# A change to a kernel

A Trainium2 kernel in raw Bass. Each change is traced through the code before it is run; then its result is given, and at the end why.

## The inputs

From the reference program:

~~~python
D_MODEL = 1024
BATCH = 1
SEQ = 256
DEPTH = 2
CHUNK = 64
Q_BLOCK = 128
HEAD_DIM = 64
EPS = 1e-6
ROPE_THETA = 500000.0
ROPE_DIMS = HEAD_DIM // 4
A_HEADS = 4
A_VDIM = 2 * HEAD_DIM
B_HEADS = 8
B_LEFT_CHUNKS = 8
B_BAND = (B_LEFT_CHUNKS + 1) * CHUNK
REL_CLIP = 128
C_HEADS = 8
BRANCH_WIDTH = 512
N_BRANCH = 3
PEER_HEADS = 8
N_KEYS = 128
N_EXPERTS = N_KEYS * N_KEYS
PEER_QDIM = 256
PEER_HALF = PEER_QDIM // 2
PEER_TOPK = 16
PEER_TOKEN_BLOCK = 128
A_QK_W = A_HEADS * 2 * HEAD_DIM
A_V_W = A_HEADS * A_VDIM
B_W = B_HEADS * HEAD_DIM
C_W = C_HEADS * HEAD_DIM
GATE_W = N_BRANCH * D_MODEL
SPLIT_SIZES = (A_QK_W, A_QK_W, A_V_W, B_W, B_W, B_W, C_W, C_W, C_W, GATE_W)
SPLIT_POINTS = tuple(int(v) for v in np.cumsum(SPLIT_SIZES)[:-1])
IN_COLS = sum(SPLIT_SIZES)
kernel_name = 'hybrid_diff_band_stickbreak_peer'
_drawn_inputs = setup_inputs
def setup_inputs(seed: int = 0) -> dict:
    key = jax.random.key(seed)
    ks = jax.random.split(key, 20)
    nrm = lambda k, shape, sc: jax.random.normal(k, shape, jnp.float32) * sc
    gain = lambda k, shape: 1.0 + 0.02 * jax.random.normal(k, shape, jnp.float32)
    return {
        'x': nrm(ks[0], (BATCH, SEQ, D_MODEL), 1.0),
        'norm1_g': gain(ks[1], (DEPTH, D_MODEL)),
        'w_in': nrm(ks[2], (DEPTH, D_MODEL, IN_COLS), D_MODEL ** -0.5),
        'a_qnorm_g': gain(ks[3], (DEPTH, HEAD_DIM)),
        'a_knorm_g': gain(ks[4], (DEPTH, HEAD_DIM)),
        'lam_q1': nrm(ks[5], (DEPTH, HEAD_DIM), 0.1),
        'lam_k1': nrm(ks[6], (DEPTH, HEAD_DIM), 0.1),
        'lam_q2': nrm(ks[7], (DEPTH, HEAD_DIM), 0.1),
        'lam_k2': nrm(ks[8], (DEPTH, HEAD_DIM), 0.1),
        'a_subln_g': gain(ks[9], (DEPTH, A_VDIM)),
        'b_qnorm_g': gain(ks[10], (DEPTH, HEAD_DIM)),
        'b_knorm_g': gain(ks[11], (DEPTH, HEAD_DIM)),
        'b_rel_bias': nrm(ks[12], (DEPTH, B_HEADS, 2 * REL_CLIP + 1), 0.1),
        'w_branch': nrm(ks[13], (DEPTH, N_BRANCH, BRANCH_WIDTH, D_MODEL), BRANCH_WIDTH ** -0.5),
        'w_out': nrm(ks[14], (DEPTH, D_MODEL, D_MODEL), D_MODEL ** -0.5),
        'norm2_g': gain(ks[15], (DEPTH, D_MODEL)),
        'peer_wq': nrm(ks[16], (DEPTH, D_MODEL, PEER_HEADS * PEER_QDIM), D_MODEL ** -0.5),
        'peer_subkeys': nrm(ks[17], (DEPTH, 2, PEER_HEADS, N_KEYS, PEER_HALF), PEER_HALF ** -0.5),
        'peer_u': nrm(ks[18], (DEPTH, N_EXPERTS, D_MODEL), D_MODEL ** -0.5),
        'peer_v': nrm(ks[19], (DEPTH, N_EXPERTS, D_MODEL), PEER_HEADS ** -0.5),
    }
def setup_inputs(seed=0):
    import zlib
    import numpy as np
    out = dict(_drawn_inputs(seed))
    spreads = {}
    factors = {'b_qnorm_g': 4.161, 'b_knorm_g': 4.197}
    for name, (base, spread) in spreads.items():
        noise = np.random.default_rng([zlib.crc32(name.encode()), seed]).standard_normal(out[name].shape)
        drawn = base * np.exp(spread * noise) if base else spread * noise
        out[name] = __import__('jax').numpy.asarray(drawn.astype(out[name].dtype))
    for name, factor in factors.items():
        out[name] = (out[name] * factor).astype(out[name].dtype)
    return out
~~~

## The kernel

This version passes the check below. Parts that the changes do not touch are left out, as marked.

~~~python
import math
from contextlib import ExitStack
import numpy as np
import concourse.bass as bass
from concourse import mybir
D, T, LAYERS = 1024, 256, 2
P = 128
TT = T // P
KC = D // P
HD = 64
A_HEADS, B_HEADS, C_HEADS = 4, 8, 8
PEER_HEADS, KEYS, TOPK = 8, 128, 16
REL = 128
SLOTS, SLOT = 4, 1024
N_QKV, N_GATE, N_BR, N_OUT, N_WQ = 36, 24, 12, 8, 16
N_STREAM = N_QKV + N_GATE + N_BR + N_OUT + N_WQ
PAIRS = KEYS // 2
N_LAYER = N_STREAM + 4 * PAIRS
ROUNDS = N_LAYER // SLOTS
N_USED = 27 + 12 + 6 + 8
UP_ORDER = (2, 1, 0)
EPS = 1e-6
SCALE = HD ** -0.5
NEG = -1e30
C_N1, C_N2, C_SUB, C_LAMI, C_OML, C_COS, C_SIN = 0, 8, 16, 17, 18, 19, 35
C_GAIN, C_LAM = 51, 307
N_PAR = 563
TOK, VV, QKT, GATE, YT, MRG, BIAS, SCR = 0, 6144, 9216, 15360, 21504, 24576, 26624, 28672
ROPE, LAMW, PAR, MASKS = MRG, MRG + 256, SCR + 3072, SCR + 3072 + 608
SRING, PTR, YSQ, YAN, UPT = 0, 1536, 2560, 3584, 4608
PQT, SSB, CAND, EQ, TOPV, TOPI, TOPF, BV, BP, PAB, PABF, BEST_D = (
# ... lines 32 to 34 left out
    def __init__(self, sem, per_layer, start=0):
        self.sem, self.per_layer, self.start = sem, per_layer, start
    def at(self, layer, n):
        return layer * self.per_layer + (self.start + n)
class Count:
    def __init__(self):
        self.n = 0
    def one(self, ins):
        self.n += 1
def build(nc, x_in, stream, w_u, w_v, subk, params, bias_in, out):
    F = mybir.dt.float32
    FR = mybir.dt.float32r
    U32 = mybir.dt.uint32
    ALU = mybir.AluOpType
    ACT = mybir.ActivationFunctionType
    AX = mybir.AxisListType
    ctx = ExitStack()
    with ctx:
        def sb(name, shape, dt=F):
            return ctx.enter_context(nc.sbuf_tensor(name, shape, dt))
        def sem(name):
            return ctx.enter_context(nc.semaphore(name))
        def overlay(*tensors):
            with ExitStack() as region:
                return [region.enter_context(nc.sbuf_tensor(n, shape, dt)) for n, shape, dt in tensors]
# ... lines 60 to 72 left out
        raw = sb("raw", [P, SLOTS, SLOT])
        w_hi = sb("w_hi", [P, SLOTS, SLOT], FR)
        w_lo = sb("w_lo", [P, SLOTS, SLOT], FR)
        hT_hi = sb("hT_hi", [P, KC, T], FR)
        hT_lo = sb("hT_lo", [P, KC, T], FR)
        hot_i, hot_j = overlay(("hot_i", [P, 2, 4, P], F), ("hot_j", [P, 2, 4, P], F))
        wgt_hi, wgt_lo = overlay(("wgt_hi", [P, 2, 512], FR), ("wgt_lo", [P, 2, 512], FR))
        x = sb("x", [P, TT, D])
        route, = overlay(("route", [P, 3, T], F))
        act_h = sb("act_h", [P, 2, 512])
        _, m_hi, m_lo = overlay(("at_tok", [P, TOK + 8], F), ("m_hi", [P, KC, T], FR), ("m_lo", [P, KC, T], FR))
        _, y_hi, y_lo = overlay(("at_qkt", [P, QKT], F), ("y_hi", [P, 3, 4, T], FR), ("y_lo", [P, 3, 4, T], FR))
        arena = sb("arena", [P, KEYS * T])
        ps = ctx.enter_context(nc.psum_tensor("ps", [P, 8, 512], F))
# ... lines 87 to 127 left out
        G = view(0, KEYS, T)
# ... lines 129 to 134 left out
        x_loaded = sem("x_loaded")
        w_loaded = [Signal(sem(f"w_loaded{s}"), ROUNDS * 16) for s in range(SLOTS)]
        hi_ready = Signal(sem("hi_ready"), N_LAYER, SLOTS)
        w_ready = Signal(sem("w_ready"), N_LAYER, SLOTS)
        w_used = Signal(sem("w_used"), N_USED)
        masks_ready = Signal(sem("masks_ready"), 1)
        y_split = Signal(sem("y_split"), 3)
# ... lines 142 to 198 left out
        hot_ready = Signal(sem("hot_ready"), 64)
        g_mm = Signal(sem("g_mm"), 64, 2)
        g_ready = Signal(sem("g_ready"), 64, 4)
        h_mm = Signal(sem("h_mm"), PAIRS, 2)
        gelu_ready = Signal(sem("gelu_ready"), PAIRS, 2)
        wgt_ready = Signal(sem("wgt_ready"), PAIRS, 2)
        v_mm = Signal(sem("v_mm"), PAIRS, 2)
        dve_chain, act_chain, pool_chain = sem("dve_chain"), sem("act_chain"), sem("pool_chain")
        dve_loop = sem("dve_loop")
        seen_sp, seen_dve, seen_pool, seen_pe = sem("seen_sp"), sem("seen_dve"), sem("seen_pool"), sem("seen_pe")
        stored = sem("stored")
        M_CT, M_G0, M_CZ, M_G4, M_G8, M_ABT = 18, 22, 26, 32, 36, 40
        def proj_bank(m):
            return m % 8 if m < 18 else (m - 18) % 4
        def gate_m(g):
            return (M_G0, M_G4, M_G8)[g // 4] + g % 4
        def used(n):
            if n < N_QKV:
                cb, k = n // 4, n % 4
                return (proj_mm, 2 * cb + 2) if k == 3 else (w_used, 3 * cb + k + 1)
            n -= N_QKV
            if n < N_GATE:
                return (proj_mm, gate_m(n // 2) + 1) if n % 2 else (w_used, 27 + n // 2 + 1)
            n -= N_GATE
            if n < N_BR:
                return up_mm, n + 1
            n -= N_BR
            if n < N_OUT:
                return (wout_mm, 2 * (n // 4) + 2) if n % 4 == 3 else (w_used, 39 + 3 * (n // 4) + n % 4 + 1)
            n -= N_OUT
            return (pq_mm, n // 2 + 1) if n % 2 else (w_used, 45 + n // 2 + 1)
        SCORE_BANK = (2, 6)
        def by_head(i):
            return (i % 8) // 4, i % 4
# ... lines 233 to 238 left out
        @block.sync
        def _(sp):
            sp.dma_start(x[:], x_in).then_inc(x_loaded, 16)
            def load(layer, n, slot, source):
                sp.wait_ge(w_ready.sem, w_ready.at(layer, n + 1 - SLOTS))
                sp.sem_inc(seen_sp, 1)
                sp.dma_start(raw[:, slot, :], source).then_inc(w_loaded[slot].sem, 16)
            with sp.Fori(0, LAYERS) as layer:
                with sp.Fori(0, N_STREAM // SLOTS) as r:
                    for k in range(SLOTS):
                        load(layer, r * SLOTS + k, k,
                             stream[bass.ds(layer * N_STREAM + (r * SLOTS + k), 1), :, :].rearrange(
                                 "a p n -> p (a n)"))
                def load_u(j, n, slot):
                    load(layer, n, slot, w_u[bass.ds(layer * KEYS + j, 1), :, :].rearrange("a p n -> p (a n)"))
                def load_v(j, n, slot):
                    load(layer, n, slot, w_v[bass.ds(layer, 1), :, bass.ds(j, 1), :].rearrange(
                        "a p b n -> p (a b n)"))
                for e in range(2):
                    load_u(e, N_STREAM + e, e)
                with sp.Fori(0, PAIRS - 1) as p:
                    for e in range(2):
                        load_u(p * 2 + (2 + e), p * 4 + (N_STREAM + 2 + e), 2 + e)
                    for e in range(2):
                        load_v(p * 2 + e, p * 4 + (N_STREAM + 4 + e), e)
                for e in range(2):
                    load_v(KEYS - 2 + e, N_LAYER - 2 + e, 2 + e)
            sp.wait_ge(layer_done.sem, layer_done.at(LAYERS, 0))
            sp.dma_start(out, x[:]).then_inc(stored, 16)
            sp.wait_ge(stored, 16)
        @block.gpsimd
        def _(pool):
            own = Count()
            def fill(t, value):
                own.one(nc.gpsimd.memset(t, value).then_inc(pool_chain, 1))
            fill(ident[:], 0.0)
            fill(blockmask[:], 0.0)
            fill(half_neg[:], -0.5)
            pool.wait_ge(pool_chain, own.n)
            own.one(nc.gpsimd.affine_select(out=ident[:], in_=ident[:], compare_op=ALU.not_equal, fill=1.0,
                                              base=0, pattern=[[-1, P]], channel_multiplier=1).then_inc(pool_chain, 1))
            own.one(nc.gpsimd.memset(blockmask[0:64, P + 64:2 * P], NEG).then_inc(pool_chain, 1))
            own.one(nc.gpsimd.iota(iota[:], pattern=[[1, P]], base=0, channel_multiplier=0,
                                     allow_small_or_imprecise_dtypes=True).then_inc(pool_chain, 1))
            pool.wait_ge(pool_chain, own.n)
            pool.sem_inc(constants, 1)
            pool.wait_ge(pool_chain, own.n)
            pool.sem_clear(pool_chain)
            own.n = 0
            with pool.Fori(0, LAYERS) as layer:
                pool.wait_ge(layer_done.sem, layer_done.at(layer, 0))
                pool.sem_inc(seen_pool, 1)
                for mask in (ones, strict, below):
                    own.one(nc.gpsimd.memset(mask, 1.0).then_inc(pool_chain, 1))
                pool.wait_ge(pool_chain, own.n)
                own.one(nc.gpsimd.affine_select(out=strict, in_=strict, compare_op=ALU.is_gt, fill=0.0, base=0,
                                                pattern=[[1, P]], channel_multiplier=-1).then_inc(pool_chain, 1))
                nc.gpsimd.affine_select(out=below, in_=below, compare_op=ALU.is_gt, fill=0.0, base=0,
                                        pattern=[[-1, P]], channel_multiplier=1).then_inc(masks_ready.sem, 1)
                def inverse_root(dst, src, count, wait_for, n, ready):
                    pool.wait_ge(wait_for.sem, wait_for.at(layer, n))
                    pool.sem_inc(seen_pool, 1)
                    own.one(nc.gpsimd.tensor_scalar(dst, src, 1.0 / count, EPS, ALU.mult, ALU.add).then_inc(pool_chain, 1))
                    pool.wait_ge(pool_chain, own.n)
                    nc.gpsimd.tensor_tensor(dst, dst, half_neg[:, 0:dst.shape[-1]], ALU.pow
                                            ).then_inc(ready.sem, 1)
                for t in range(TT):
                    inverse_root(rstd[:, t:t + 1], ssq[:, t:t + 1], D, squared, t + 1, rstd_ready)
                pool.wait_ge(bias_loaded.sem, bias_loaded.at(layer, 16))
                pool.sem_inc(seen_pool, 1)
                nc.gpsimd.tensor_tensor(bias[:], bias[:],
                                        blockmask[:].unsqueeze(1).broadcast_to([P, B_HEADS, 2 * P]),
                                        ALU.add).then_inc(bias_ready.sem, 1)
                for i in range(8):
                    inverse_root(qk_rs[:, i, :], qk_ss[:, i, :], HD, ss_ready, i + 1, qkrs_ready)
                for t in range(TT):
                    inverse_root(ya_rs[:, t, :], ya_ss[:, t, :], P, ya_ssr, t + 1, ya_rsr)
                for t in range(TT):
                    inverse_root(rstd[:, t:t + 1], ssq[:, t:t + 1], D, squared, TT + t + 1, rstd_ready)
                pool.wait_ge(pool_chain, own.n)
                pool.sem_clear(pool_chain)
                own.n = 0
        @block.tensor
        def _(pe):
            mm = nc.tensor.matmul
            for s in (h_mm, v_mm, g_mm):
                pe.sem_inc(s.sem, s.start)
            def product(out_, left, right, start, stop, group=False):
                mm(out_, left[0], right[0], start=start, stop=False, skip_group_check=group)
                mm(out_, left[0], right[1], start=False, stop=False, skip_group_check=group)
                return mm(out_, left[1], right[0], start=False, stop=stop, skip_group_check=group)
            pe.wait_ge(constants, 1)
            def transposes(dst, src, count):
                for q in range(count):
                    last = nc.tensor.transpose(dst[:, q * P:(q + 1) * P], src[:, q * P:(q + 1) * P], ident[:])
                return last
            with pe.Fori(0, LAYERS) as layer:
# ... lines 336 to 369 left out
                    def bank_free(t):
                        if 2 * cb + t >= 8:
                            pe.wait_ge(proj_ev.sem, proj_ev.at(layer, 2 * cb + t - 7))
                    by_token((hT_hi, hT_lo), lambda t: proj_bank(2 * cb + t), 4 * cb, proj_mm, bank_free)
                def feature_tile(m, ten, t):
                    transposes(ps[:, proj_bank(m), :], tok[:, ten, t, :], 4).then_inc(proj_mm.sem, 1)
# ... lines 376 to 378 left out
                def gate_tiles(g0):
                    for g in range(g0, g0 + 4):
                        pe.wait_ge(proj_ev.sem, proj_ev.at(layer, gate_m(g) - 3))
                        by_feature(proj_bank(gate_m(g)), N_QKV + 2 * g, proj_mm)
# ... lines 383 to 511 left out
                    last = mm(ps[:, 4 + n, :], ident[:], x[:, n // 2, (n % 2) * 512:(n % 2 + 1) * 512],
                              start=True, stop=False, skip_group_check=True)
                last.then_inc(x_parked.sem, 1)
                for t in range(TT):
                    pe.wait_ge(rt_ready.sem, rt_ready.at(layer, t + 1))
                    transposes(ps[:, t, :], rt_tok[:, t, :, :].rearrange("p a b -> p (a b)"), 3
                               ).then_inc(rtT_mm.sem, 1)
                pe.wait_ge(route_ready.sem, route_ready.at(layer, 2))
                pe.sem_inc(seen_pe, 1)
                with pe.Fori(0, T // 16) as it:
                    for b in range(4):
                        pe.wait_ge(hot_ready.sem, hot_ready.at(layer, it * 4 + (b + 1)))
                        pe.wait_ge(g_ready.sem, g_ready.at(layer, it * 4 + (b - 3)))
                        for q in range(4):
                            last = mm(ps[:, b, q * P:(q + 1) * P], hot_i[:, b % 2, q, :],
                                      hot_j[:, b % 2, q, :], start=True, stop=True)
                        last.then_inc(g_mm.sem, 1)
                def hidden(p, k, slot, n):
                    pe.wait_ge(gelu_ready.sem, gelu_ready.at(layer, p - 1))
                    for e in range(2):
                        pe.wait_ge(w_ready.sem, w_ready.at(layer, n + (e + 1)))
                        for kc in range(KC):
                            last = product(ps[:, k, e * T:(e + 1) * T],
                                           [w[:, slot + e, kc * P:(kc + 1) * P] for w in (w_hi, w_lo)],
                                           [h[:, kc, :] for h in (hT_hi, hT_lo)], start=(kc == 0), stop=(kc == KC - 1))
                    last.then_inc(h_mm.sem, 1)
                def expert_out(p, k, slot, n, final=False):
                    pe.wait_ge(wgt_ready.sem, wgt_ready.at(layer, p + 1))
                    for e in range(2):
                        pe.wait_ge(w_ready.sem, w_ready.at(layer, n + (e + 1)))
                        for t in range(TT):
                            for half in range(2):
                                last = product(ps[:, 4 + 2 * t + half, :],
                                               [w[:, k, e * T + t * P:e * T + (t + 1) * P] for w in (wgt_hi, wgt_lo)],
                                               [w[:, slot + e, half * 512:(half + 1) * 512] for w in (w_hi, w_lo)],
                                               start=False, stop=(final and e == 1), group=True)
                    last.then_inc(v_mm.sem, 1)
                def u_and_v(p, k):
                    hidden(p + 1, 1 - k, 2, p * 4 + (N_STREAM + 2))
                    expert_out(p, k, 0, p * 4 + (N_STREAM + 4))
                pe.wait_ge(g_ready.sem, g_ready.at(layer, 64))
                hidden(0, 0, 0, N_STREAM)
                u_and_v(0, 0)
                with pe.Fori(0, PAIRS // 2 - 1) as it:
                    u_and_v(it * 2 + 1, 1)
                    u_and_v(it * 2 + 2, 0)
                expert_out(PAIRS - 1, 1, 2, N_LAYER - 2, final=True)
        @block.scalar
        def _(act):
            f = nc.scalar.activation
            own = Count()
            for s in (g_ready, gelu_ready, hi_ready):
                act.sem_inc(s.sem, s.start)
            act.wait_ge(x_loaded, 16)
            act.wait_ge(constants, 1)
            with act.Fori(0, LAYERS) as layer:
# ... lines 568 to 570 left out
                act.dma_start(bias[:].rearrange("p a b -> p (a b)"),
                              bias_in[bass.ds(layer, 1), :, :].rearrange("a p n -> p (a n)")).then_inc(bias_loaded.sem, 16)
                def split(n):
                    if n < SLOTS:
                        act.wait_ge(v_mm.sem, v_mm.at(layer, n // 2 - 1))
                    else:
                        sig, count = used(n - SLOTS)
                        act.wait_ge(sig.sem, sig.at(layer, count))
                    w = w_loaded[n % SLOTS]
                    act.wait_ge(w.sem, w.at(layer, 16 * (n // SLOTS + 1)))
                    f(w_hi[:, n % SLOTS, :], raw[:, n % SLOTS, :], ACT.Copy).then_inc(hi_ready.sem, 1)
                def square_sums():
                    for t in range(TT):
                        f(nsq[:, t, :], x[:, t, :], ACT.Square, accum_out=ssq[:, t:t + 1]
                          ).then_inc(squared.sem, 1)
# ... lines 586 to 603 left out
                def take_feature_tile(m, ten, t):
                    act.wait_ge(proj_mm.sem, proj_mm.at(layer, m + 1))
                    f(qkT[:, ten, :, t * P:(t + 1) * P], ps[:, proj_bank(m), :].rearrange("p (a b) -> p a b", a=4),
                      ACT.Copy).then_inc(proj_ev.sem, 1)
# ... lines 608 to 677 left out
                    split(n + SLOTS)
                act.wait_ge(x_mid.sem, x_mid.at(layer, 4))
                square_sums()
                for n in range(N_WQ // 2):
                    if n < 6:
                        for k in range(2):
                            split(N_STREAM - N_WQ + 2 * n + k + SLOTS)
                    act.wait_ge(pq_mm.sem, pq_mm.at(layer, n + 1))
                    f(pqT[:, 2 * n:2 * n + 2, :], ps[:, 4 + n % 4, :].rearrange("p (a b) -> p a b", a=2),
                      ACT.Copy).then_inc(pq_ready.sem, 1)
                for n in range(8):
                    act.wait_ge(s_mm.sem, s_mm.at(layer, n + 1))
                    f(scores[:, n // 4, (n % 4) * 4:(n % 4) * 4 + 4, :],
                      ps[:, n, :].rearrange("p (a b) -> p a b", a=4), ACT.Copy).then_inc(s_ready.sem, 1)
                for t in range(TT):
                    act.wait_ge(best_ready.sem, best_ready.at(layer, t + 1))
                    f(bd[:, t, :], bd[:, t, :], ACT.Exp).then_inc(best_exp.sem, 1)
                    act.wait_ge(rtT_mm.sem, rtT_mm.at(layer, t + 1))
                    f(route[:, :, t * P:(t + 1) * P], ps[:, t, 0:3 * P].rearrange("p (a b) -> p a b", a=3),
                      ACT.Copy).then_inc(route_ready.sem, 1)
                with act.Fori(0, T // 16) as it:
                    for b in range(4):
                        act.wait_ge(g_mm.sem, g_mm.at(layer, it * 4 + (b + 1)))
                        f(G[:, :, bass.ds(it * 16 + b * 4, 4)],
                          ps[:, b, :].rearrange("p (t j) -> p j t", t=4), ACT.Copy
                          ).then_inc(g_ready.sem, 1)
                def split_e(slot, rnd, sig, count):
                    act.wait_ge(sig.sem, sig.at(layer, count))
                    act.wait_ge(w_loaded[slot].sem, w_loaded[slot].at(layer, rnd * 16 + 16))
                    f(w_hi[:, slot, :], raw[:, slot, :], ACT.Copy).then_inc(hi_ready.sem, 1)
                def experts(p, k, first=False):
                    rnd = p + N_STREAM // SLOTS
                    for e in range(2):
                        sig, count = used(N_STREAM - 2 + e) if first else (h_mm, p + 1)
                        split_e(2 + e, rnd, sig, count)
                    act.wait_ge(h_mm.sem, h_mm.at(layer, p + 1))
                    act.wait_ge(wgt_ready.sem, wgt_ready.at(layer, p - 1))
                    f(act_h[:, k, :], ps[:, k, :], ACT.Gelu).then_inc(gelu_ready.sem, 1)
                    for e in range(2):
                        sig, count = (h_mm, 1) if first else (v_mm, p)
                        split_e(e, rnd + 1, sig, count)
                for e in range(2):
                    split_e(e, N_STREAM // SLOTS, *used(N_STREAM - SLOTS + e))
                experts(0, 0, first=True)
                with act.Fori(0, PAIRS // 2 - 1) as it:
                    for k in range(2):
                        experts(it * 2 + (k + 1), 1 - k)
                for e in range(2):
                    split_e(2 + e, ROUNDS - 1, h_mm, PAIRS)
                act.wait_ge(h_mm.sem, h_mm.at(layer, PAIRS))
                f(act_h[:, 1, :], ps[:, 1, :], ACT.Gelu).then_inc(gelu_ready.sem, 1)
                act.wait_ge(act_chain, own.n)
                act.sem_clear(act_chain)
                own.n = 0
        @block.vector
        def _(dve):
# ... lines 734 to 739 left out
            with dve.Fori(0, LAYERS) as layer:
                def split(n):
                    for i in n:
                        dve.wait_ge(hi_ready.sem, hi_ready.at(layer, i + 1))
                        v.tensor_tensor(w_lo[:, i % SLOTS, :], raw[:, i % SLOTS, :],
                                        w_hi[:, i % SLOTS, :].bitcast(F), ALU.subtract).then_inc(w_ready.sem, 1)
# ... lines 746 to 957 left out
                def top(values, best, where_):
                    for r, vals_ in enumerate(values):
                        own.one(v.max(best[r][:, 0:8], vals_).then_inc(dve_chain, 1))
                    dve.wait_ge(dve_chain, own.n)
                    for r, vals_ in enumerate(values):
                        own.one(v.max_index(where_[r][:, 0:8], best[r][:, 0:8], vals_).then_inc(dve_chain, 1))
                    dve.wait_ge(dve_chain, own.n)
                    for r, vals_ in enumerate(values):
                        own.one(v.match_replace(vals_, best[r][:, 0:8], vals_, -3.0e38).then_inc(dve_chain, 1))
                    dve.wait_ge(dve_chain, own.n)
                    for r, vals_ in enumerate(values):
                        own.one(v.max(best[r][:, 8:16], vals_).then_inc(dve_chain, 1))
                    dve.wait_ge(dve_chain, own.n)
                    for r, vals_ in enumerate(values):
                        own.one(v.max_index(where_[r][:, 8:16], best[r][:, 8:16], vals_).then_inc(dve_chain, 1))
                    dve.wait_ge(dve_chain, own.n)
                for t in range(TT):
                    dve.wait_ge(s_ready.sem, s_ready.at(layer, 4 * (t + 1)))
                    dve.sem_inc(seen_dve, 1)
                    top([scores[:, t, ch, :] for ch in range(16)], [topv[:, t, ch, :] for ch in range(16)],
# ... lines 978 to 985 left out
                    v.tensor_tensor(bd[:, t, :].rearrange("p (h k) -> p h k", h=8), bestv[:, t, :, :],
                                    bestv[:, t, :, 0:1].broadcast_to([P, 8, 16]), ALU.subtract
                                    ).then_inc(best_ready.sem, 1)
                    own.one(v.tensor_scalar(pab[:, 0, :, :], bestp[:, t, :, :], 4, None, ALU.logical_shift_right).then_inc(dve_chain, 1))
                    own.one(v.tensor_scalar(pab[:, 1, :, :], bestp[:, t, :, :], 15, None, ALU.bitwise_and).then_inc(dve_chain, 1))
                    dve.wait_ge(dve_chain, own.n)
                    own.one(v.tensor_copy(pabf[:], pab[:]).then_inc(dve_chain, 1))
# ... lines 993 to 999 left out
                    for s, e in ((0, eq), (1, eq2)):
                        own.one(v.tensor_tensor(e[:], e[:], keys[:, :, s, :].unsqueeze(2).broadcast_to([P, 8, 16, 16]),
                                                  ALU.mult).then_inc(dve_chain, 1))
                    dve.wait_ge(dve_chain, own.n)
                    for s, e in ((0, eq), (1, eq2)):
                        own.one(v.tensor_reduce(rt_tok[:, t, s, :].rearrange("p (h k) -> p h k", h=8), e[:], AX.X,
                                                  ALU.add).then_inc(dve_chain, 1))
                    dve.wait_ge(best_exp.sem, best_exp.at(layer, t + 1))
                    if t:
                        dve.wait_ge(rt_ready.sem, rt_ready.at(layer, t))
                    own.one(v.tensor_reduce(gsum[:], bd[:, t, :].rearrange("p (h k) -> p h k", h=8), AX.X, ALU.add).then_inc(dve_chain, 1))
# ... lines 1011 to 1014 left out
                                    bd[:, t, :].rearrange("p (h k) -> p h k", h=8),
                                    ginv[:].unsqueeze(2).broadcast_to([P, 8, 16]), ALU.mult
                                    ).then_inc(rt_ready.sem, 1)
                dve.wait_ge(x_parked.sem, x_parked.at(layer, 1))
                dve.sem_inc(seen_dve, 1)
                dve.wait_ge(route_ready.sem, route_ready.at(layer, 2))
                dve.sem_inc(seen_dve, 1)
                with dve.Fori(0, T // 16) as it:
                    for b in range(4):
                        dve.wait_ge(g_mm.sem, g_mm.at(layer, it * 4 + (b - 1)))
                        dve.sem_inc(seen_dve, 1)
                        for q in range(4):
# ... lines 1027 to 1030 left out
                                                   ALU.is_equal)
                        last.then_inc(hot_ready.sem, 1)
                def split_e(n, slot):
                    dve.wait_ge(hi_ready.sem, hi_ready.at(layer, n + 1))
                    v.tensor_tensor(w_lo[:, slot, :], raw[:, slot, :], w_hi[:, slot, :].bitcast(F), ALU.subtract
                                    ).then_inc(w_ready.sem, 1)
                def weigh(p, k, at):
                    dve.wait_ge(gelu_ready.sem, gelu_ready.at(layer, p + 1))
                    a = act_h[:, k, :].rearrange("p (a b) -> p a b", a=2)
                    v.tensor_tensor(a, a, G[:, at, :], ALU.mult).then_inc(dve_loop, 1)
                    dve.wait_ge(dve_loop, 1)
                    dve.sem_inc(seen_dve, 1)
                    dve.wait_ge(v_mm.sem, v_mm.at(layer, p - 1))
                    v.tensor_copy(wgt_hi[:, k, :], act_h[:, k, :]).then_inc(dve_loop, 1)
                    dve.wait_ge(dve_loop, 2)
                    dve.sem_clear(dve_loop)
                    v.tensor_tensor(wgt_lo[:, k, :], act_h[:, k, :], wgt_hi[:, k, :].bitcast(F), ALU.subtract
                                    ).then_inc(wgt_ready.sem, 1)
                def experts(p, k, at):
                    for e in range(2):
                        split_e(p * 4 + (N_STREAM + 2 + e), 2 + e)
                    weigh(p, k, at)
                    for e in range(2):
                        split_e(p * 4 + (N_STREAM + 4 + e), e)
                dve.wait_ge(g_ready.sem, g_ready.at(layer, 64))
                dve.sem_inc(seen_dve, 1)
                for e in range(2):
                    split_e(N_STREAM + e, e)
                experts(0, 0, slice(0, 2))
                with dve.Fori(0, PAIRS // 2 - 1) as it:
                    for k in range(2):
                        experts(it * 2 + (k + 1), 1 - k, bass.ds(it * 4 + 2 * (k + 1), 2))
                for e in range(2):
                    split_e(N_LAYER - 2 + e, 2 + e)
                weigh(PAIRS - 1, 1, slice(KEYS - 2, KEYS))
                dve.wait_ge(v_mm.sem, v_mm.at(layer, PAIRS))
                v.tensor_copy(x[:].rearrange("p t (a b) -> p (t a) b", a=2), ps[:, 4:8, :]
                              ).then_inc(layer_done.sem, 1)
# ... lines 1069 to 1071 left out
def kernel(x, norm1_g, w_in, a_qnorm_g, a_knorm_g, lam_q1, lam_k1, lam_q2, lam_k2, a_subln_g, b_qnorm_g,
# ... lines 1073 to 1075 left out
    L = LAYERS
    f32 = np.float32
    def arr(a):
        return np.asarray(a)
    def chunk_pairs(w, blocks):
        return w.reshape(L, 4, 2, P, blocks, 512).transpose(0, 4, 1, 3, 2, 5).reshape(L, 4 * blocks, P, SLOT)
    def columns(w):
        n = w.shape[-1] // P
        return w.reshape(L, KC, P, n, P).transpose(0, 3, 2, 1, 4).reshape(L, n, P, SLOT)
# ... lines 1085 to 1092 left out
    w_u = arr(peer_u).reshape(L, P, KEYS, KC, P).transpose(0, 2, 4, 3, 1).reshape(L * KEYS, P, SLOT)
    w_v = arr(peer_v).reshape(L, P, KEYS, SLOT)
    subk = arr(peer_subkeys).transpose(0, 4, 2, 1, 3).reshape(L, P, 16 * P)
    def everywhere(a):
        return np.broadcast_to(a[:, None, :], (L, P, a.shape[-1]))
# ... lines 1098 to 1101 left out
    def table(a):
        return np.broadcast_to(a.astype(f32).reshape(TT, P, 8).transpose(1, 0, 2).reshape(1, P, 16), (L, P, 16))
# ... lines 1104 to 1119 left out
    args = [nc.dram_tensor(k, a.shape, mybir.dt.from_np(a.dtype), kind="ExternalInput").ap()
            for k, a in arrays.items()]
    out = nc.dram_tensor("out_0", (P, TT, D), mybir.dt.float32, kind="ExternalOutput").ap()
# ... lines 1123 to 1126 left out
~~~

## The check

Each version is built for the chip and then run in the instruction-level simulator with its race detector on. The run must end, and the outputs must be finite and agree with the reference within bounds. A version can fail by a data race, a semaphore race, a deadlock, NaN or inf, wrong values, a read of memory that it has not written, or a refusal by the build. The simulator fills memory that was never written with NaN and refuses most reads of bytes that still belong to an earlier tile.

## Change 1, to the kernel above

~~~diff
--- before.py
+++ after.py
@@ -15,7 +15,12 @@
 N_QKV, N_GATE, N_BR, N_OUT, N_WQ = 36, 24, 12, 8, 16
 N_STREAM = N_QKV + N_GATE + N_BR + N_OUT + N_WQ
 PAIRS = KEYS // 2
+EARLY = 20
+LATE = PAIRS - EARLY
+N_EARLY = 2 * EARLY
 N_LAYER = N_STREAM + 4 * PAIRS
+N_DVE = N_LAYER - N_EARLY
+N_V = N_STREAM + 4 * LATE
 ROUNDS = N_LAYER // SLOTS
 N_USED = 27 + 12 + 6 + 8
 UP_ORDER = (2, 1, 0)
@@ -75,10 +80,11 @@
         w_lo = sb("w_lo", [P, SLOTS, SLOT], FR)
         hT_hi = sb("hT_hi", [P, KC, T], FR)
         hT_lo = sb("hT_lo", [P, KC, T], FR)
+        g_part_b = sb("g_part_b", [P, 2 * EARLY, 4])
         hot_i, hot_j = overlay(("hot_i", [P, 2, 4, P], F), ("hot_j", [P, 2, 4, P], F))
         wgt_hi, wgt_lo = overlay(("wgt_hi", [P, 2, 512], FR), ("wgt_lo", [P, 2, 512], FR))
         x = sb("x", [P, TT, D])
-        route, = overlay(("route", [P, 3, T], F))
+        route, g_part_a = overlay(("route", [P, 3, T], F), ("g_part_a", [P, 2 * EARLY, 4], F))
         act_h = sb("act_h", [P, 2, 512])
         _, m_hi, m_lo = overlay(("at_tok", [P, TOK + 8], F), ("m_hi", [P, KC, T], FR), ("m_lo", [P, KC, T], FR))
         _, y_hi, y_lo = overlay(("at_qkt", [P, QKT], F), ("y_hi", [P, 3, 4, T], FR), ("y_lo", [P, 3, 4, T], FR))
@@ -135,7 +141,12 @@
         x_loaded = sem("x_loaded")
         w_loaded = [Signal(sem(f"w_loaded{s}"), ROUNDS * 16) for s in range(SLOTS)]
         hi_ready = Signal(sem("hi_ready"), N_LAYER, SLOTS)
-        w_ready = Signal(sem("w_ready"), N_LAYER, SLOTS)
+        w_ready = Signal(sem("w_ready"), N_DVE, SLOTS)
+        early_ready = Signal(sem("early_ready"), N_EARLY)
+        early_mm = Signal(sem("early_mm"), EARLY)
+        early_gelu = Signal(sem("early_gelu"), EARLY, 2)
+        part_ready = Signal(sem("part_ready"), 64)
+        part_used = Signal(sem("part_used"), 64, 2)
         w_used = Signal(sem("w_used"), N_USED)
         masks_ready = Signal(sem("masks_ready"), 1)
         y_split = Signal(sem("y_split"), 3)
@@ -199,8 +210,8 @@
         hot_ready = Signal(sem("hot_ready"), 64)
         g_mm = Signal(sem("g_mm"), 64, 2)
         g_ready = Signal(sem("g_ready"), 64, 4)
-        h_mm = Signal(sem("h_mm"), PAIRS, 2)
-        gelu_ready = Signal(sem("gelu_ready"), PAIRS, 2)
+        h_mm = Signal(sem("h_mm"), LATE, 2)
+        gelu_ready = Signal(sem("gelu_ready"), LATE, 2)
         wgt_ready = Signal(sem("wgt_ready"), PAIRS, 2)
         v_mm = Signal(sem("v_mm"), PAIRS, 2)
         dve_chain, act_chain, pool_chain = sem("dve_chain"), sem("act_chain"), sem("pool_chain")
@@ -239,30 +250,43 @@
         @block.sync
         def _(sp):
             sp.dma_start(x[:], x_in).then_inc(x_loaded, 16)
-            def load(layer, n, slot, source):
-                sp.wait_ge(w_ready.sem, w_ready.at(layer, n + 1 - SLOTS))
+            def load(layer, n, slot, source, early=False):
+                if early:
+                    sp.wait_ge(early_ready.sem, early_ready.at(layer, n))
+                else:
+                    sp.wait_ge(w_ready.sem, w_ready.at(layer, n))
                 sp.sem_inc(seen_sp, 1)
                 sp.dma_start(raw[:, slot, :], source).then_inc(w_loaded[slot].sem, 16)
             with sp.Fori(0, LAYERS) as layer:
                 with sp.Fori(0, N_STREAM // SLOTS) as r:
                     for k in range(SLOTS):
-                        load(layer, r * SLOTS + k, k,
+                        load(layer, r * SLOTS + (k + 1 - SLOTS), k,
                              stream[bass.ds(layer * N_STREAM + (r * SLOTS + k), 1), :, :].rearrange(
                                  "a p n -> p (a n)"))
-                def load_u(j, n, slot):
-                    load(layer, n, slot, w_u[bass.ds(layer * KEYS + j, 1), :, :].rearrange("a p n -> p (a n)"))
+                def load_u(j, n, slot, early=False):
+                    load(layer, n, slot, w_u[bass.ds(layer * KEYS + j, 1), :, :].rearrange("a p n -> p (a n)"), early)
                 def load_v(j, n, slot):
                     load(layer, n, slot, w_v[bass.ds(layer, 1), :, bass.ds(j, 1), :].rearrange(
                         "a p b n -> p (a b n)"))
+                for i in range(SLOTS):
+                    load_u(2 * LATE + i, N_STREAM + i + 1 - SLOTS, i)
+                with sp.Fori(1, N_EARLY // SLOTS) as r:
+                    for i in range(SLOTS):
+                        load_u(r * SLOTS + (2 * LATE + i), r * SLOTS + (i + 1 - SLOTS), i, early=True)
+                for i in range(SLOTS):
+                    load_u(i, N_EARLY + i + 1 - SLOTS, i, early=True)
                 for e in range(2):
-                    load_u(e, N_STREAM + e, e)
-                with sp.Fori(0, PAIRS - 1) as p:
+                    load_v(e, N_STREAM + 1 + e, e)
+                with sp.Fori(1, LATE - 1) as p:
                     for e in range(2):
-                        load_u(p * 2 + (2 + e), p * 4 + (N_STREAM + 2 + e), 2 + e)
+                        load_u(p * 2 + (2 + e), p * 4 + (N_STREAM - 1 + e), 2 + e)
                     for e in range(2):
-                        load_v(p * 2 + e, p * 4 + (N_STREAM + 4 + e), e)
+                        load_v(p * 2 + e, p * 4 + (N_STREAM + 1 + e), e)
                 for e in range(2):
-                    load_v(KEYS - 2 + e, N_LAYER - 2 + e, 2 + e)
+                    load_v(2 * LATE - 2 + e, N_V - 5 + e, 2 + e)
+                with sp.Fori(0, N_EARLY // SLOTS) as r:
+                    for i in range(SLOTS):
+                        load_v(r * SLOTS + (2 * LATE + i), r * SLOTS + (N_V + i + 1 - SLOTS), i)
             sp.wait_ge(layer_done.sem, layer_done.at(LAYERS, 0))
             sp.dma_start(out, x[:]).then_inc(stored, 16)
             sp.wait_ge(stored, 16)
@@ -285,6 +309,7 @@
             pool.wait_ge(pool_chain, own.n)
             pool.sem_clear(pool_chain)
             own.n = 0
+            pool.sem_inc(part_used.sem, part_used.start)
             with pool.Fori(0, LAYERS) as layer:
                 pool.wait_ge(layer_done.sem, layer_done.at(layer, 0))
                 pool.sem_inc(seen_pool, 1)
@@ -315,6 +340,19 @@
                     inverse_root(ya_rs[:, t, :], ya_ss[:, t, :], P, ya_ssr, t + 1, ya_rsr)
                 for t in range(TT):
                     inverse_root(rstd[:, t:t + 1], ssq[:, t:t + 1], D, squared, TT + t + 1, rstd_ready)
+                with pool.Fori(0, N_EARLY // SLOTS) as r:
+                    for i in range(SLOTS):
+                        pool.wait_ge(hi_ready.sem, hi_ready.at(layer, r * SLOTS + (N_STREAM + i + 1)))
+                        pool.sem_inc(seen_pool, 1)
+                        nc.gpsimd.tensor_tensor(w_lo[:, i, :], raw[:, i, :], w_hi[:, i, :].bitcast(F), ALU.subtract
+                                                ).then_inc(early_ready.sem, 1)
+                with pool.Fori(0, T // 16) as it:
+                    for b in range(4):
+                        pool.wait_ge(part_ready.sem, part_ready.at(layer, it * 4 + (b + 1)))
+                        pool.sem_inc(seen_pool, 1)
+                        early = G[:, 2 * LATE:KEYS, bass.ds(it * 16 + b * 4, 4)]
+                        nc.gpsimd.tensor_tensor(early, early, (g_part_a, g_part_b)[b % 2][:], ALU.mult
+                                                ).then_inc(part_used.sem, 1)
                 pool.wait_ge(pool_chain, own.n)
                 pool.sem_clear(pool_chain)
                 own.n = 0
@@ -512,10 +550,22 @@
                     last = mm(ps[:, 4 + n, :], ident[:], x[:, n // 2, (n % 2) * 512:(n % 2 + 1) * 512],
                               start=True, stop=False, skip_group_check=True)
                 last.then_inc(x_parked.sem, 1)
+                with pe.Fori(0, EARLY // 2) as r:
+                    for k in range(2):
+                        pe.wait_ge(early_gelu.sem, early_gelu.at(layer, r * 2 + (k - 1)))
+                        for e in range(2):
+                            pe.wait_ge(early_ready.sem, early_ready.at(layer, r * SLOTS + (2 * k + e + 1)))
+                            for kc in range(KC):
+                                last = product(ps[:, 2 + k, e * T:(e + 1) * T],
+                                               [w[:, 2 * k + e, kc * P:(kc + 1) * P] for w in (w_hi, w_lo)],
+                                               [h[:, kc, :] for h in (hT_hi, hT_lo)], start=(kc == 0),
+                                               stop=(kc == KC - 1))
+                        last.then_inc(early_mm.sem, 1)
                 for t in range(TT):
                     pe.wait_ge(rt_ready.sem, rt_ready.at(layer, t + 1))
                     transposes(ps[:, t, :], rt_tok[:, t, :, :].rearrange("p a b -> p (a b)"), 3
                                ).then_inc(rtT_mm.sem, 1)
+                pe.wait_ge(early_gelu.sem, early_gelu.at(layer, EARLY))
                 pe.wait_ge(route_ready.sem, route_ready.at(layer, 2))
                 pe.sem_inc(seen_pe, 1)
                 with pe.Fori(0, T // 16) as it:
@@ -552,15 +602,20 @@
                 pe.wait_ge(g_ready.sem, g_ready.at(layer, 64))
                 hidden(0, 0, 0, N_STREAM)
                 u_and_v(0, 0)
-                with pe.Fori(0, PAIRS // 2 - 1) as it:
+                with pe.Fori(0, LATE // 2 - 1) as it:
                     u_and_v(it * 2 + 1, 1)
                     u_and_v(it * 2 + 2, 0)
-                expert_out(PAIRS - 1, 1, 2, N_LAYER - 2, final=True)
+                expert_out(LATE - 1, 1, 2, N_V - 2)
+                with pe.Fori(0, EARLY // 2 - 1) as it:
+                    for k in range(2):
+                        expert_out(it * 2 + (LATE + k), k, 2 * k, it * SLOTS + (N_V + 2 * k))
+                expert_out(PAIRS - 2, 0, 0, N_DVE - 4)
+                expert_out(PAIRS - 1, 1, 2, N_DVE - 2, final=True)
         @block.scalar
         def _(act):
             f = nc.scalar.activation
             own = Count()
-            for s in (g_ready, gelu_ready, hi_ready):
+            for s in (g_ready, gelu_ready, hi_ready, early_gelu):
                 act.sem_inc(s.sem, s.start)
             act.wait_ge(x_loaded, 16)
             act.wait_ge(constants, 1)
@@ -678,10 +733,17 @@
                     split(n + SLOTS)
                 act.wait_ge(x_mid.sem, x_mid.at(layer, 4))
                 square_sums()
+                def split_e(slot, rnd, sig, count):
+                    act.wait_ge(sig.sem, sig.at(layer, count))
+                    act.wait_ge(w_loaded[slot].sem, w_loaded[slot].at(layer, rnd * 16 + 16))
+                    f(w_hi[:, slot, :], raw[:, slot, :], ACT.Copy).then_inc(hi_ready.sem, 1)
                 for n in range(N_WQ // 2):
                     if n < 6:
                         for k in range(2):
                             split(N_STREAM - N_WQ + 2 * n + k + SLOTS)
+                    if n == 7:
+                        for e in range(2):
+                            split_e(e, N_STREAM // SLOTS, *used(N_STREAM - SLOTS + e))
                     act.wait_ge(pq_mm.sem, pq_mm.at(layer, n + 1))
                     f(pqT[:, 2 * n:2 * n + 2, :], ps[:, 4 + n % 4, :].rearrange("p (a b) -> p a b", a=2),
                       ACT.Copy).then_inc(pq_ready.sem, 1)
@@ -689,26 +751,48 @@
                     act.wait_ge(s_mm.sem, s_mm.at(layer, n + 1))
                     f(scores[:, n // 4, (n % 4) * 4:(n % 4) * 4 + 4, :],
                       ps[:, n, :].rearrange("p (a b) -> p a b", a=4), ACT.Copy).then_inc(s_ready.sem, 1)
-                for t in range(TT):
+                def early_pair(q, k, rnd, first=False):
+                    for e in range(2):
+                        sig, count = used(N_STREAM - 2 + e) if first else (early_mm, q)
+                        split_e(2 * (1 - k) + e, rnd, sig, count)
+                    act.wait_ge(early_mm.sem, early_mm.at(layer, q + 1))
+                    f(G[:, bass.ds(q * 2 + 2 * LATE, 2), :] if not first else G[:, 2 * LATE:2 * LATE + 2, :],
+                      ps[:, 2 + k, :].rearrange("p (a b) -> p a b", a=2), ACT.Gelu).then_inc(early_gelu.sem, 1)
+                def early_pairs(q0, count):
+                    with act.Fori(0, count // 2) as r:
+                        for k in range(2):
+                            early_pair(r * 2 + (q0 + k), 1 - k, r + (N_STREAM // SLOTS + (q0 + k + 1) // 2))
+                def exponents(t):
                     act.wait_ge(best_ready.sem, best_ready.at(layer, t + 1))
                     f(bd[:, t, :], bd[:, t, :], ACT.Exp).then_inc(best_exp.sem, 1)
+                early_pair(0, 0, N_STREAM // SLOTS, first=True)
+                early_pairs(1, EARLY // 2)
+                exponents(0)
+                early_pairs(EARLY // 2 + 1, EARLY // 2 - 2)
+                exponents(1)
+                for e in range(2):
+                    split_e(e, (N_STREAM + N_EARLY) // SLOTS, early_mm, EARLY - 1)
+                act.wait_ge(early_mm.sem, early_mm.at(layer, EARLY))
+                f(G[:, KEYS - 2:KEYS, :], ps[:, 3, :].rearrange("p (a b) -> p a b", a=2), ACT.Gelu
+                  ).then_inc(early_gelu.sem, 1)
+                for t in range(TT):
                     act.wait_ge(rtT_mm.sem, rtT_mm.at(layer, t + 1))
                     f(route[:, :, t * P:(t + 1) * P], ps[:, t, 0:3 * P].rearrange("p (a b) -> p a b", a=3),
                       ACT.Copy).then_inc(route_ready.sem, 1)
                 with act.Fori(0, T // 16) as it:
                     for b in range(4):
                         act.wait_ge(g_mm.sem, g_mm.at(layer, it * 4 + (b + 1)))
-                        f(G[:, :, bass.ds(it * 16 + b * 4, 4)],
-                          ps[:, b, :].rearrange("p (t j) -> p j t", t=4), ACT.Copy
+                        act.wait_ge(part_used.sem, part_used.at(layer, it * 4 + (b - 1)))
+                        tokens = ps[:, b, :].rearrange("p (t j) -> p j t", t=4)
+                        f((g_part_a, g_part_b)[b % 2][:], tokens[:, 2 * LATE:KEYS, :], ACT.Copy
+                          ).then_inc(part_ready.sem, 1)
+                        f(G[:, 0:2 * LATE, bass.ds(it * 16 + b * 4, 4)], tokens[:, 0:2 * LATE, :], ACT.Copy
                           ).then_inc(g_ready.sem, 1)
-                def split_e(slot, rnd, sig, count):
-                    act.wait_ge(sig.sem, sig.at(layer, count))
-                    act.wait_ge(w_loaded[slot].sem, w_loaded[slot].at(layer, rnd * 16 + 16))
-                    f(w_hi[:, slot, :], raw[:, slot, :], ACT.Copy).then_inc(hi_ready.sem, 1)
+                FIRST = (N_STREAM + N_EARLY) // SLOTS
                 def experts(p, k, first=False):
-                    rnd = p + N_STREAM // SLOTS
+                    rnd = p + FIRST
                     for e in range(2):
-                        sig, count = used(N_STREAM - 2 + e) if first else (h_mm, p + 1)
+                        sig, count = (early_mm, EARLY) if first else (h_mm, p + 1)
                         split_e(2 + e, rnd, sig, count)
                     act.wait_ge(h_mm.sem, h_mm.at(layer, p + 1))
                     act.wait_ge(wgt_ready.sem, wgt_ready.at(layer, p - 1))
@@ -716,16 +800,19 @@
                     for e in range(2):
                         sig, count = (h_mm, 1) if first else (v_mm, p)
                         split_e(e, rnd + 1, sig, count)
-                for e in range(2):
-                    split_e(e, N_STREAM // SLOTS, *used(N_STREAM - SLOTS + e))
+                act.wait_ge(part_used.sem, part_used.at(layer, 64))
                 experts(0, 0, first=True)
-                with act.Fori(0, PAIRS // 2 - 1) as it:
+                with act.Fori(0, LATE // 2 - 1) as it:
                     for k in range(2):
                         experts(it * 2 + (k + 1), 1 - k)
                 for e in range(2):
-                    split_e(2 + e, ROUNDS - 1, h_mm, PAIRS)
-                act.wait_ge(h_mm.sem, h_mm.at(layer, PAIRS))
+                    split_e(2 + e, FIRST + LATE - 1, h_mm, LATE)
+                act.wait_ge(h_mm.sem, h_mm.at(layer, LATE))
                 f(act_h[:, 1, :], ps[:, 1, :], ACT.Gelu).then_inc(gelu_ready.sem, 1)
+                with act.Fori(0, EARLY // 2) as it:
+                    for k in range(2):
+                        for e in range(2):
+                            split_e(2 * k + e, it + (FIRST + LATE), v_mm, it * 2 + (LATE - 1 + k))
                 act.wait_ge(act_chain, own.n)
                 act.sem_clear(act_chain)
                 own.n = 0
@@ -971,7 +1058,7 @@
                     for r, vals_ in enumerate(values):
                         own.one(v.max_index(where_[r][:, 8:16], best[r][:, 8:16], vals_).then_inc(dve_chain, 1))
                     dve.wait_ge(dve_chain, own.n)
-                for t in range(TT):
+                def choose(t):
                     dve.wait_ge(s_ready.sem, s_ready.at(layer, 4 * (t + 1)))
                     dve.sem_inc(seen_dve, 1)
                     top([scores[:, t, ch, :] for ch in range(16)], [topv[:, t, ch, :] for ch in range(16)],
@@ -986,6 +1073,7 @@
                     v.tensor_tensor(bd[:, t, :].rearrange("p (h k) -> p h k", h=8), bestv[:, t, :, :],
                                     bestv[:, t, :, 0:1].broadcast_to([P, 8, 16]), ALU.subtract
                                     ).then_inc(best_ready.sem, 1)
+                def places(t):
                     own.one(v.tensor_scalar(pab[:, 0, :, :], bestp[:, t, :, :], 4, None, ALU.logical_shift_right).then_inc(dve_chain, 1))
                     own.one(v.tensor_scalar(pab[:, 1, :, :], bestp[:, t, :, :], 15, None, ALU.bitwise_and).then_inc(dve_chain, 1))
                     dve.wait_ge(dve_chain, own.n)
@@ -1004,6 +1092,7 @@
                     for s, e in ((0, eq), (1, eq2)):
                         own.one(v.tensor_reduce(rt_tok[:, t, s, :].rearrange("p (h k) -> p h k", h=8), e[:], AX.X,
                                                   ALU.add).then_inc(dve_chain, 1))
+                def weights(t):
                     dve.wait_ge(best_exp.sem, best_exp.at(layer, t + 1))
                     if t:
                         dve.wait_ge(rt_ready.sem, rt_ready.at(layer, t))
@@ -1015,6 +1104,12 @@
                                     bd[:, t, :].rearrange("p (h k) -> p h k", h=8),
                                     ginv[:].unsqueeze(2).broadcast_to([P, 8, 16]), ALU.mult
                                     ).then_inc(rt_ready.sem, 1)
+                choose(0)
+                places(0)
+                choose(1)
+                weights(0)
+                places(1)
+                weights(1)
                 dve.wait_ge(x_parked.sem, x_parked.at(layer, 1))
                 dve.sem_inc(seen_dve, 1)
                 dve.wait_ge(route_ready.sem, route_ready.at(layer, 2))
@@ -1031,7 +1126,7 @@
                                                    ALU.is_equal)
                         last.then_inc(hot_ready.sem, 1)
                 def split_e(n, slot):
-                    dve.wait_ge(hi_ready.sem, hi_ready.at(layer, n + 1))
+                    dve.wait_ge(hi_ready.sem, hi_ready.at(layer, n + (N_EARLY + 1)))
                     v.tensor_tensor(w_lo[:, slot, :], raw[:, slot, :], w_hi[:, slot, :].bitcast(F), ALU.subtract
                                     ).then_inc(w_ready.sem, 1)
                 def weigh(p, k, at):
@@ -1057,12 +1152,27 @@
                 for e in range(2):
                     split_e(N_STREAM + e, e)
                 experts(0, 0, slice(0, 2))
-                with dve.Fori(0, PAIRS // 2 - 1) as it:
+                with dve.Fori(0, LATE // 2 - 1) as it:
                     for k in range(2):
                         experts(it * 2 + (k + 1), 1 - k, bass.ds(it * 4 + 2 * (k + 1), 2))
                 for e in range(2):
-                    split_e(N_LAYER - 2 + e, 2 + e)
-                weigh(PAIRS - 1, 1, slice(KEYS - 2, KEYS))
+                    split_e(N_V - 2 + e, 2 + e)
+                weigh(LATE - 1, 1, slice(2 * LATE - 2, 2 * LATE))
+                dve.wait_ge(part_used.sem, part_used.at(layer, 64))
+                dve.sem_inc(seen_dve, 1)
+                with dve.Fori(0, EARLY // 2) as it:
+                    for k in range(2):
+                        at = bass.ds(it * 4 + (2 * LATE + 2 * k), 2)
+                        dve.wait_ge(v_mm.sem, v_mm.at(layer, it * 2 + (LATE + k - 1)))
+                        v.tensor_copy(wgt_hi[:, k, :].rearrange("p (a b) -> p a b", a=2), G[:, at, :]
+                                      ).then_inc(dve_loop, 1)
+                        dve.wait_ge(dve_loop, 1)
+                        dve.sem_clear(dve_loop)
+                        v.tensor_tensor(wgt_lo[:, k, :].rearrange("p (a b) -> p a b", a=2), G[:, at, :],
+                                        wgt_hi[:, k, :].bitcast(F).rearrange("p (a b) -> p a b", a=2), ALU.subtract
+                                        ).then_inc(wgt_ready.sem, 1)
+                        for e in range(2):
+                            split_e(it * SLOTS + (N_V + 2 * k + e), 2 * k + e)
                 dve.wait_ge(v_mm.sem, v_mm.at(layer, PAIRS))
                 v.tensor_copy(x[:].rearrange("p t (a b) -> p (t a) b", a=2), ps[:, 4:8, :]
                               ).then_inc(layer_done.sem, 1)
~~~

### Trace

**Step 1. Inventory.**
- Constants: EARLY=20, LATE=44, N_EARLY=40, N_DVE=312, N_V=272. N_LAYER=352, ROUNDS=88 and N_STREAM=96 are unchanged.
- SBUF: `g_part_b` gets new space. `g_part_a` joins `route` in the overlay under `act_h`.
- Semaphores: `w_ready` drops to 312 per layer; `h_mm` and `gelu_ready` drop to 44; five new signals.
- SP: 40 U tiles (keys 88..127) load early, and their V tiles load last.
- Pool: writes `w_lo` for early tiles, then multiplies early `G` by the route part.
- PE: 20 early pairs in banks 2 and 3; late and early V loops.
- ACT: early splits, Gelu into `G[:, 88:128, :]`, `exponents` moved, two copies per routing bank.
- DVE: choose/places/weights reordered, `hi_ready` offset by 40, early weights taken from `G`.

**Step 2. Are space and overlay sizes sound?** `hot_i`+`hot_j` are 8192 B, as are the `wgt` pair and `x`. `route` is 3072 B and `g_part_a` 40·4·4 = 640 B, so 3712 B lie inside the 4096 B of `act_h`. Printed tensors total 3·16384 + 2·8192 + 8192 + 4096 + 131072 = 208896 B, and `g_part_b` makes 209536 B. Against about 208 KiB usable, about 3,300 B remain. Among the small tensors, `ident` takes 512 B, `blockmask` 1024 B and `iota` 512 B; the declarations are in left-out lines, so the total cannot be formed. Nothing printed overruns.

**Step 3. Does SP overwrite `raw` too soon?** Stream loads keep the threshold n−3. First early U: `N_STREAM + i + 1 - SLOTS` = 93+i, meaning stream tile 92+i was split. For r=1, i=0 the wait is `early_ready` 1; for r=9, i=3 it is 36. Late U 0..3 wait for 37..40. Then `load_v(e, 97+e)` waits for DVE items 96+e. Loop p=1 loads U4 on count 99, p=42 loads U86 on 263. The last late V waits 267+e. Early V r=0 waits 269+i, and slot i last held DVE item 268+i. Every threshold names the previous split of that slot. Pool reads `raw` only after ACT's `hi_ready`, so ACT's read is covered too.

**Step 4. Do ACT's rounds match loads?** Per slot: 24 stream, 10 early, 44 late, 10 early V = 88, equal to ROUNDS. At n==7, `split_e(e, 24, used(92+e))` gives `w_used` 52 and `pq_mm` 7, both met before `pq_mm` 8, so it does not wait on itself. Pair q splits tiles 2q+2 and 2q+3: q=1 uses slots 0,1 in round 25; q=2 slots 2,3 round 25; q=11 slots 0,1 round 24+6=30; q=18 slots 2,3 round 33. Late U0,U1 take round 34 on `early_mm` 19. Late experts end with slot 2,3 at round 77, and early V begins at 78 and ends at 87. All agree.

**Step 5. Who writes and frees `w_hi`/`w_lo`?** Before pair q, `early_mm` ≥ q frees the opposite slots. Pool waits `hi_ready` 96+i+1 and writes `w_lo`; PE waits `early_ready` 2q+e+1. For late items, DVE waits n+41: item 96 waits 137, which is ACT's late U0. Tail: pair 44 on slots 0,1 waits `v_mm` 43, where pair 42 was the last user; pair 45 on slots 2,3 waits 44. PE reads items 272.., and finally 308 and 310. These counts close. Layer 1's start waits 63 and 64 V completions for slots 0 and 2, matching pairs 62 and 63.

**Step 6. PSUM banks 2 and 3.** Pair q uses bank 2+q%2 and waits `early_gelu` q−1, which includes pair q−2. Could pair 0 overwrite a score still being copied? Its tiles were split before the score copies, so `early_ready` does not protect it. PE issues parking into banks 4..7 first; the wait guarding that is left out. If it is the needed `s_ready` for those banks, ACT's in-order copies put banks 2 and 3 earlier; the PSUM page of the Trainium skill states the ScalarE queue is strict FIFO. The printed lines do not show it. Routing waits `early_gelu.at(layer, EARLY)` before reusing banks 2 and 3. Parked banks 4..7 are untouched by early `start` flags, since the zero region is one bank.

**Step 7. Arena overlap.** Early Gelu writes columns 88·256 = 22528 through 32767 while DVE still selects experts. BIAS, PAR and SCR lie there, but their attention and norm uses precede the query products. The selector's offsets (`PQT` ... `BEST_D`) are in left-out lines. From visible shapes: `pqT` 4096 and `scores` 4096, candidate and two equality tiles about 2048 each, top lists about 1536, the rest about 2000. That sum is below 22528, though the offsets themselves are unseen.

**Step 8. Early G through Pool.** `early` is [P,40,4] at `G[:, 88:128, 4 tokens]`, and the part is [P,40,4]. Both are SBUF, legal for Pool. Gelu writes are ordered by `early_gelu` 20 to PE, `g_mm` to ACT, `part_ready` to Pool. Item i waits i−1 uses, so the buffer user i−2 is finished. ACT writes `act_h` over `g_part_a` only after `part_used` 64. DVE also waits 64 before reading early `G`. `G[:, 0:88, :]` remains guarded by `g_ready` 64.

**Step 9. DVE reorder.** `places(0)` finishes its equality reads under `dve_chain`; `choose(1)` waits the accumulated count after its first `max` calls, which write the t=1 list. `weights(0)` uses `bd[:,0]` and `gsum`, not the selector's scratch as far as printed. `weights(1)` still waits `rt_ready` 1 before rewriting `gsum`. `exponents(0)` needs only `choose(0)`, so ACT sitting among early pairs makes no cycle.

**Step 10. Tail and `dve_loop`.** Pair 44 waits `v_mm` 43, so `wgt` slot 0 (pair 42) is free; pair 63 waits 62 for slot 1. `dve_loop` enters at 0 because `weigh` clears it; one increment, wait 1, clear, on one engine. PE waits `wgt_ready` p+1: 45 for pair 44. No cycle: ACT for pair 46 waits `v_mm` 45, which needs pair 44 only. Keys covered: 0..87 late, 88..127 early, each once; `final=True` sits on pair 63.

**Step 11. Forecast.** No fault follows from printed lines. Riskiest is the early Gelu into `G` while selection scratch is live; its bound rests on shapes and unseen offsets. The riskiest visible access, ACT's write of `act_h` over `g_part_a`, closes with `act.wait_ge(part_used.sem, part_used.at(layer, 64))`. The version should pass, with residual doubt for arena offsets and small-tensor space.

Verdict before the run: it passes the check (chance of passing: 82 in 100).

### Result

The version passed the check.

## Why change 1 passed

A near version failed with a data race:

~~~text
RaceCondition: Single-core race (core 0)
WRITE(act_h) without proper synchronization with prior op READ(g_part_a) which is Pool instruction #148, but this WRITE is only synchronized with Pool instructions through #147.
Prior Instruction I-687 :  PL TensorTensor out=[dt.float32@arena_set:R[Pool_tmp_692][[32768, 128], [256, 40], [1, 4]]] in=[dt.float32@arena_set:R[Pool_tmp_692][[32768, 128], [256, 40], [1, 4]], dt.float32@g_part_a_set:[[160, 128], [1, 160]]] op=AluOpType.mult  update:S[part_used]++1
[cut]
~~~

From that version to this one:

~~~diff
--- before.py
+++ after.py
@@ -801,4 +801,5 @@
                         sig, count = (h_mm, 1) if first else (v_mm, p)
                         split_e(e, rnd + 1, sig, count)
+                act.wait_ge(part_used.sem, part_used.at(layer, 64))
                 experts(0, 0, first=True)
                 with act.Fori(0, LATE // 2 - 1) as it:
~~~

The change puts `g_part_a` beside `route` under `act_h`. `route` takes bytes 0 to 3071 and `g_part_a` bytes 3072 to 3711, which lies in `act_h[:, 1, :]` (bytes 2048 to 4095). Pool reads `g_part_a` in the routing loop, and ACT later writes `act_h` with Gelu.

ACT's own loop leaves a gap. Item i waits `part_used.at(layer, it * 4 + (b - 1))`; with the start of 2 cancelling, that means i−1 finished Pool products. Item 63 therefore proves only items 0 to 61. Item 62 has `b` = 2 and reads `g_part_a`; item 63 reads `g_part_b`. The `g_ready` and `h_mm` counts come from ACT and PE and carry no Pool product beyond item 61.

`act.wait_ge(part_used.sem, part_used.at(layer, 64))` before `experts(0, 0, first=True)` closes the gap. Without it the checker reported `WRITE(act_h)` against `READ(g_part_a)`, Pool instruction #148, with order only through #147. That fits item 62, likely against the Gelu of `experts(1, 1)`, the first write into those bytes; the message does not print the ACT instruction.

The rule comes from the code and the message: a semaphore wait does not cover that semaphore's increments beyond its count, and overlaid names share bytes. The chip was not run.

The trace in hindsight. Step 8 decided it: "ACT writes `act_h` over `g_part_a` only after `part_used` 64", after finding that item i waits for i−1 uses. Step 2 gave the overlap, 3072 + 640 = 3712 of 4096 B. Steps 6 and 7 rested partly on left-out lines: the guard before parking, and the selection scratch offsets. Step 2 could not form the full space total. The pass settles all three doubts for the checker: no conflict in banks 2 and 3, no overlap of early `G` with live scratch, and no shortage of space.

To carry over. When a buffer newly shares bytes with a tensor written later, count how many of the other engine's reads the last ping-pong wait covers; it lags, so the later write needs a wait that covers the last read of those bytes.
